# A change to a kernel

A Trainium2 kernel in Tile. Each change is traced through the code before it is run; then its result is given, and at the end why.

## The inputs

From the reference program:

~~~python
D_MODEL = 1024
BATCH = 1
SEQ = 256
DEPTH = 2
HEAD_DIM = 64
N_HEADS = D_MODEL // HEAD_DIM
D_MIX = N_HEADS * HEAD_DIM
H_A = N_HEADS // 2
H_B = N_HEADS - H_A
H_C = N_HEADS // 2
H_D = N_HEADS - H_C
D_FF = 256 * ((8 * D_MODEL + 3 * 256 - 1) // (3 * 256))
FFN_RES_WEIGHT = 0.5
Q_BLOCK = 128
MOBA_BLOCK = 256
MOBA_TOPK = 3
MOBA_Q_BLOCK = 64
DILATED_BRANCHES = ((128, 1), (512, 4), (2048, 16))
ROPE_THETA = 10000.0
RMS_EPS = 1e-6
N_EVEN = (DEPTH + 1) // 2
N_ODD = DEPTH // 2
kernel_name = 'hybrid_sb_moba_fox_dilated_macaron'
_drawn_inputs = setup_inputs
def setup_inputs(seed: int = 0) -> dict:
    key = jax.random.key(seed)
    ks = jax.random.split(key, 20)
    def normal(k, shape, scale):
        return jax.random.normal(k, shape, jnp.float32) * scale
    def gain(k, shape):
        return 1.0 + 0.02 * jax.random.normal(k, shape, jnp.float32)
    return {
        'x': normal(ks[0], (BATCH, SEQ, D_MODEL), 1.0),
        'norm_ffn1': gain(ks[1], (DEPTH, D_MODEL)),
        'ffn1_w_gate': normal(ks[2], (DEPTH, D_MODEL, D_FF), D_MODEL ** -0.5),
        'ffn1_w_up': normal(ks[3], (DEPTH, D_MODEL, D_FF), D_MODEL ** -0.5),
        'ffn1_w_down': normal(ks[4], (DEPTH, D_FF, D_MODEL), D_FF ** -0.5),
        'norm_mix': gain(ks[5], (DEPTH, D_MODEL)),
        'w_in_ab': normal(ks[6], (N_EVEN, D_MODEL, 3 * D_MIX), D_MODEL ** -0.5),
        'g_q_b': gain(ks[7], (N_EVEN, HEAD_DIM)),
        'g_k_b': gain(ks[8], (N_EVEN, HEAD_DIM)),
        'w_in_cd': normal(ks[9], (N_ODD, D_MODEL, 3 * D_MIX + H_C), D_MODEL ** -0.5),
        'b_f': normal(ks[10], (N_ODD, H_C), 0.1),
        'g_q_c': gain(ks[11], (N_ODD, HEAD_DIM)),
        'g_k_c': gain(ks[12], (N_ODD, HEAD_DIM)),
        'g_q_d': gain(ks[13], (N_ODD, HEAD_DIM)),
        'g_k_d': gain(ks[14], (N_ODD, HEAD_DIM)),
        'w_out': normal(ks[15], (DEPTH, D_MIX, D_MODEL), D_MIX ** -0.5),
        'norm_ffn2': gain(ks[16], (DEPTH, D_MODEL)),
        'ffn2_w_gate': normal(ks[17], (DEPTH, D_MODEL, D_FF), D_MODEL ** -0.5),
        'ffn2_w_up': normal(ks[18], (DEPTH, D_MODEL, D_FF), D_MODEL ** -0.5),
        'ffn2_w_down': normal(ks[19], (DEPTH, D_FF, D_MODEL), D_FF ** -0.5),
    }
def setup_inputs(seed=0):
    import zlib
    import numpy as np
    out = dict(_drawn_inputs(seed))
    spreads = {}
    factors = {'norm_ffn1': 4.433,
     'norm_mix': 3.46,
     'g_q_b': 8.0,
     'g_k_b': 8.0,
     'b_f': 6.388,
     'g_q_c': 21.405,
     'g_k_c': 22.801,
     'g_q_d': 8.0,
     'g_k_d': 8.0,
     'norm_ffn2': 5.673}
    for name, (base, spread) in spreads.items():
        noise = np.random.default_rng([zlib.crc32(name.encode()), seed]).standard_normal(out[name].shape)
        drawn = base * np.exp(spread * noise) if base else spread * noise
        out[name] = __import__('jax').numpy.asarray(drawn.astype(out[name].dtype))
    for name, factor in factors.items():
        out[name] = (out[name] * factor).astype(out[name].dtype)
    return out
~~~

## The kernel

This version passes the check below.

~~~python
import numpy as np
from contextlib import ExitStack
import concourse.bass as bass
import concourse.tile as tile
from concourse import mybir
from concourse._compat import with_exitstack
F32 = mybir.dt.float32
F32R = mybir.dt.float32r
BF = mybir.dt.bfloat16
AF = mybir.ActivationFunctionType
ALU = mybir.AluOpType
AX = mybir.AxisListType
PE = mybir.EngineType.PE
P = 128
TAIL = 3
LEAD_R, LEAD_N, LEAD_F, OVER = 9.0, 5.5, 8.0, 10
LEAD_X = ((1.7, 1.7), (1.7, 3.0))
LEAD_0 = 3.0
PACE = ((2.4, 2.4), (2.6, 2.4))
D = 1024
KT = D // P
DFF = 2816
FT = DFF // P
SEQ = 256
HD = 64
EPS = 1e-6
NEG = -3.0e38
_CONST_COLS = {}
def _host_consts():
    r = np.arange(P)
    row, col = r[:, None], r[None, :]
    parts = {}
    parts["ident"] = np.eye(P)
    d_off = P + row - col
    d_dia = row - col
    def weight(d):
        w = (d <= 128) * 1.0 + (d % 4 == 0) + (d % 16 == 0)
        return np.where(d >= 0, w, 0.0)
    one = np.ones((P, P))
    parts["neg_d"] = np.where(weight(d_off) == 0, NEG, 0.0)
    parts["neg_q"] = np.where(col > row, NEG, 0.0)
    parts["neg_t"] = np.where(row >= col, NEG, 0.0)
    parts["le"] = np.where(row <= col, 1.0, 0.0)
    parts["w_dil"] = np.concatenate([weight(d_dia), weight(d_off), weight(d_dia)], axis=1)
    parts["suf"] = np.where(row > col, -1.0, 0.0)
    parts["nones"] = -one
    inv = np.float32(1.0) / (np.float32(10000.0) ** (np.arange(0, HD, 2, dtype=np.float32) / np.float32(HD)))
    ang = np.arange(SEQ, dtype=np.float32)[:, None] * inv[None, :]
    c, s = np.cos(ang), np.sin(ang)
    cc = np.concatenate([c, c], axis=1).reshape(2, P, HD).transpose(1, 0, 2).reshape(P, 2 * HD)
    ss = np.concatenate([-s, s], axis=1).reshape(2, P, HD).transpose(1, 0, 2).reshape(P, 2 * HD)
    parts["cc"] = cc
    parts["ss"] = ss
    o = 0
    for n, a in parts.items():
        _CONST_COLS[n] = (o, a.shape[1])
        o += a.shape[1]
    return np.concatenate([a.astype(np.float32) for a in parts.values()], axis=1)
_CONSTS = _host_consts()
def bcast_rows(ap, offset, n):
    return bass.AP(tensor=ap.tensor, offset=ap.offset + offset, ap=[[0, P], [1, n]])
class Weave:
    def __init__(self):
        self.t = 0.0
        self.tasks = []
    def spawn(self, gen, delay=0.0):
        task = [self.t + delay, gen, False]
        self.tasks.append(task)
        return task
    def _run(self, task):
        try:
            task[0] = self.t + next(task[1])
        except StopIteration:
            task[2] = True
            self.tasks.remove(task)
    def poll(self):
        while self.tasks:
            task = min(self.tasks, key=lambda k: k[0])
            if task[0] > self.t:
                return
            self._run(task)
    def join(self, *tasks):
        while not all(k[2] for k in tasks):
            task = min(self.tasks, key=lambda k: k[0])
            self.t = max(self.t, task[0])
            self._run(task)
@with_exitstack
def trunk(ctx, tc, a, out):
    nc = tc.nc
    const = ctx.enter_context(tc.tile_pool(name="const", bufs=1))
    keep = ctx.enter_context(tc.tile_pool(name="keep", bufs=1))
    raw_p = ctx.enter_context(tc.tile_pool(name="raw", bufs=3))
    spl_p = ctx.enter_context(tc.tile_pool(name="spl", bufs=9))
    gain_p = ctx.enter_context(tc.tile_pool(name="gain", bufs=1))
    xpool = ctx.enter_context(tc.tile_pool(name="xp", bufs=1))
    small = ctx.enter_context(tc.tile_pool(name="small", bufs=4))
    psum = ctx.enter_context(tc.tile_pool(name="psum", bufs=2, space=bass.MemoryType.PSUM))
    ctx.enter_context(tc.manual_schedule(engines={PE}))
    pe = Weave()
    seen = {}
    def nm(s):
        seen[s] = seen.get(s, 0) + 1
        return f"{s}_{seen[s]}"
    def bank(tag, bufs):
        return psum.tile([P, 512], F32, tag=tag, bufs=bufs, name=nm(tag))
    def acc():
        return bank("acc", 3)
    def obank():
        return bank("o", 1)
    def zbank():
        return bank("z", 2)
    def tbank():
        return bank("t", 2)
    def mm(o, lhsT, rhs, start, stop=True):
        n = int(np.prod(rhs.shape[1:]))
        nc.tensor.matmul(o, lhsT, rhs, start=start, stop=stop, skip_group_check=True)
        pe.t += max(0.107, n * (4 if rhs.dtype == F32 else 1) / 2400)
    def mm3(ps, xh, xl, wh, wl, first, last):
        mm(ps, xh, wh, first, False)
        mm(ps, xh, wl, False, False)
        mm(ps, xl, wh, False, last)
    def transposes(src, n):
        tb = tbank()
        for j in range(n):
            nc.tensor.transpose(tb[:, j * P:(j + 1) * P], src[:, j * P:(j + 1) * P], ident)
            pe.t += 0.107
        return tb
    x = [keep.tile([P, D], F32, name=f"x{t}") for t in range(2)]
    ident = const.tile([P, P], F32, name="ident")
    ones = const.tile([P, P], F32, name="ones")
    mhalf = const.tile([P, 16], F32, name="mhalf")
    nc.gpsimd.memset(ones, 1.0)
    nc.gpsimd.memset(mhalf, -0.5)
    def load_x(t):
        nc.sync.dma_start(x[t], a["x"][0, t * P:(t + 1) * P, :])
    def load_gain(src, layer, queue=nc.scalar):
        g = gain_p.tile([P, D], F32, tag="gain", name=nm("gain"))
        queue.dma_start(g, bcast_rows(src, layer * D, D))
        return g
    identb = const.tile([P, P], BF, name="identb")
    negb = const.tile([P, 3, P], BF, name="negb")
    late = {}
    def load_consts():
        c0 = _CONST_COLS["le"][0]
        cst = const.tile([P, _CONSTS.shape[1] - c0], F32, name="cst")
        nc.sync.dma_start(cst, a["consts"][:, c0:])
        tmp = raw_p.tile([P, c0 - P], F32, tag="raw", name="tmp")
        nc.sync.dma_start(tmp, a["consts"][:, P:c0])
        nc.gpsimd.tensor_copy(identb, ident)
        nc.gpsimd.tensor_copy(negb.rearrange("p a b -> p (a b)"), tmp[:, 0:3 * P])
        late["cst"] = cst, c0
    def cv(n):
        o, w = _CONST_COLS[n]
        cst, c0 = late["cst"]
        return cst[:, o - c0:o - c0 + w]
    def rpow(ss, n, width):
        m = small.tile([P, width], F32, tag=f"ms{width}", name=nm("ms"))
        nc.vector.tensor_scalar(m, ss, 1.0 / n, EPS, op0=ALU.mult, op1=ALU.add)
        r = small.tile([P, width], F32, tag=f"rp{width}", name=nm("rp"))
        nc.gpsimd.tensor_tensor(r, m, mhalf[:, :width], op=ALU.pow)
        return r
    first_units = []
    def unit(src, shape):
        w = raw_p.tile([P, *shape], F32, tag="raw", name=nm("raw"))
        n = shape[0] // 2
        if first_units:
            for i in range(2):
                nc.sync.dma_start(w[:, i * n:(i + 1) * n], src[:, i * n:(i + 1) * n])
            first_units.pop()()
        else:
            nc.sync.dma_start(w, src)
        parts = []
        for i in range(2):
            wi = w[:, i * n:(i + 1) * n]
            hi = spl_p.tile([P, n, shape[1]], F32R, tag="hi", name=nm("hi"))
            lo = spl_p.tile([P, n, shape[1]], F32R, tag="lo", name=nm("lo"))
            nc.scalar.copy(hi, wi)
            nc.vector.tensor_sub(lo, wi, hi.bitcast(F32))
            parts.append((hi, lo))
        return lambda k: tuple(v[:, k % n] for v in parts[k // n])
    def col_units(src, c0, width):
        per = 4 if width == 512 else 8
        us = [unit(src[k0 * P:(k0 + per) * P, c0:c0 + width].rearrange("(k p) n -> p k n", p=P), [per, width])
              for k0 in range(0, KT, per)]
        return lambda k: us[k // per](k % per)
    def split_evac(ps, hi, lo, n):
        v = ps[:, :n * P].rearrange("p (c t) -> p c t", t=P)
        nc.scalar.copy(hi, v)
        nc.vector.tensor_sub(lo, v, hi.bitcast(F32))
    def residual(ps, t, h, scale):
        sl = slice(h * 512, (h + 1) * 512)
        nc.vector.scalar_tensor_tensor(x[t][:, sl], ps, scale, x[t][:, sl], op0=ALU.mult, op1=ALU.add)
    class Normed:
        def __init__(self, g):
            self.hi, self.lo = [xpool.tile([P, KT, SEQ], F32R, tag=f"xt{i}", name=nm("xt")) for i in range(2)]
            self.rb = xpool.tile([P, SEQ], F32, tag="rb", bufs=2, name=nm("rb"))
            self.g, self.r, self.ready, self.rdone, self.xg = g, [None, None], [[], []], [None, None], [[], []]
        def start(self, t, h, ps=None, scale=1.0, lead=None, gain=None):
            self.ready[t].append(pe.spawn(self.transpose(t, h, ps, scale, lead or LEAD_X[t][h], gain)))
        def transpose(self, t, h, ps, scale, lead, gain):
            tk, sl, kk = slice(t * P, (t + 1) * P), slice(h * 512, (h + 1) * 512), slice(4 * h, 4 * h + 4)
            if ps is not None:
                residual(ps, t, h, scale)
            xg = xpool.tile([P, 512], F32, tag="xg", bufs=2, name=nm("xg"))
            nc.vector.tensor_mul(xg, x[t][:, sl], self.g[:, sl] if gain is None else gain)
            self.xg[t].append(xg)
            yield lead
            split_evac(transposes(xg, 4), self.hi[:, kk, tk], self.lo[:, kk, tk], 4)
            if h == 1:
                self.rdone[t] = pe.spawn(self.inverse(t, self.xg[t]))
        def inverse(self, t, junk):
            sq = small.tile([P, 2], F32, tag="sq", name=nm("sq"))
            for h in range(2):
                nc.scalar.activation(junk[h], x[t][:, h * 512:(h + 1) * 512], AF.Square, accum_out=sq[:, h:h + 1])
            ss = small.tile([P, 1], F32, tag="ss", name=nm("ss"))
            nc.vector.tensor_add(ss, sq[:, 0:1], sq[:, 1:2])
            self.r[t] = rpow(ss, D, 1)
            diag = xpool.tile([P, P], F32, tag="diag", name=nm("diag"))
            nc.gpsimd.tensor_mul(diag, ident, self.r[t].to_broadcast([P, P]))
            yield 5.0
            tb = tbank()
            mm(tb[:, :P], ones, diag, True)
            nc.scalar.copy(self.rb[:, t * P:(t + 1) * P], tb[:, :P])
    def token_major(xt, src, c0, new, done):
        w = col_units(src, c0, 512)
        for t in range(2):
            pe.join(*xt.ready[t])
            tk = slice(t * P, (t + 1) * P)
            ps = new()
            for k in range(KT):
                wh, wl = w(k)
                mm3(ps, xt.hi[:, k, tk], xt.lo[:, k, tk], wh, wl, k == 0, k == KT - 1)
                pe.poll()
            done(t, ps)
    def feature_major(xt, src, c0, width, new, done):
        w = col_units(src, c0, width)
        pe.join(*xt.rdone)
        for f in range(width // P):
            if f % 2 == 0:
                ps = new()
            pf = ps[:, (f % 2) * SEQ:(f % 2 + 1) * SEQ]
            fc = slice(f * P, (f + 1) * P)
            for k in range(KT):
                wh, wl = w(k)
                mm(pf, wh[:, fc], xt.hi[:, k], k == 0, False)
                mm(pf, wh[:, fc], xt.lo[:, k], False, False)
                mm(pf, wl[:, fc], xt.hi[:, k], False, k == KT - 1)
                pe.poll()
            if f % 2 == 1:
                done(f // 2, ps)
    def row_gemm(lhs, src, row0, tail, n_units, done):
        pss = {}
        units = []
        def run(u, t, hs):
            for k in range(2):
                hi, lo = units[u](k)
                kk = 2 * u + k
                for h in hs:
                    if (t, h) not in pss:
                        pss[t, h] = obank() if (t, h) == (1, 1) else acc()
                    mm3(pss[t, h], lhs(t, 0, kk), lhs(t, 1, kk), hi[:, h * 512:(h + 1) * 512],
                        lo[:, h * 512:(h + 1) * 512], kk == 0, kk == 2 * n_units - 1)
                    pe.poll()
        for u in range(n_units):
            r0 = row0 + 2 * u * P
            units.append(unit(src[r0:r0 + 2 * P, :].rearrange("(k p) n -> p k n", p=P), [2, D]))
            if u < n_units - tail:
                run(u, 0, (0, 1))
                run(u, 1, (0, 1))
        for t in range(2):
            for h in range(2):
                for u in range(n_units - tail, n_units):
                    run(u, t, (h,))
                done(t, h, pss[t, h])
    def ffn(layer, wg, wu, wd, xt, done):
        with tc.tile_pool(name=nm("ffn"), bufs=1) as fp:
            hh = fp.tile([P, FT, SEQ], F32R, name=nm("hh"))
            hl = fp.tile([P, FT, SEQ], F32R, name=nm("hl"))
            sg, first = {}, []
            def new(tag, bufs):
                return fp.tile([P, 512], F32, tag=tag, bufs=bufs, name=nm(tag))
            def gate0(t, pg):
                pe.join(xt.rdone[t]) if xt.r[t] is None else None
                sg[t] = new("sg", 3)
                nc.scalar.activation(sg[t], pg, AF.Silu, scale=xt.r[t])
            def up0(t, pu):
                first.append(pe.spawn(hidden0(t, pu)))
            def hidden0(t, pu):
                h = new("h", 2)
                nc.vector.tensor_mul(h, pu, sg[t])
                yield 1.2
                tb = transposes(h, 4)
                split_evac(tb, hh[:, 0:4, t * P:(t + 1) * P], hl[:, 0:4, t * P:(t + 1) * P], 4)
            token_major(xt, wg[layer], 0, acc, gate0)
            token_major(xt, wu[layer], 0, zbank, up0)
            two = lambda v: v.rearrange("p (f t) -> p f t", t=SEQ)
            rb2 = xt.rb.unsqueeze(1).to_broadcast([P, 2, SEQ])
            for c0 in range(512, DFF, 512):
                width = min(512, DFF - c0)
                def gate(i, pg):
                    sg[i] = new("sg", 3)
                    nc.vector.tensor_mul(two(sg[i]), two(pg), rb2)
                    nc.scalar.activation(sg[i], sg[i], AF.Silu)
                def up(i, pu):
                    h = new("h", 2)
                    nc.vector.tensor_mul(h, pu, sg[i])
                    ft = slice(c0 // P + 2 * i, c0 // P + 2 * i + 2)
                    nc.scalar.copy(hh[:, ft], two(h))
                    nc.vector.tensor_sub(hl[:, ft], two(h), hh[:, ft].bitcast(F32))
                feature_major(xt, wg[layer], c0, width, acc, gate)
                feature_major(xt, wu[layer], c0, width, zbank, up)
            half = []
            for t in range(2):
                half.append(small.tile([P, 1], F32, tag="half", bufs=2, name=nm("half")))
                nc.gpsimd.tensor_scalar(half[t], xt.r[t], 0.5, 0.0, op0=ALU.mult, op1=ALU.add)
            pe.join(*first)
            row_gemm(lambda t, i, k: (hh, hl)[i][:, k, t * P:(t + 1) * P], wd[layer], 0, TAIL, FT // 2,
                     lambda t, h, ps: done(t, h, ps, half[t]))
    def mix(layer, xt, done):
        with tc.tile_pool(name=nm("mix"), bufs=1) as mp:
            _mix(mp, layer, xt, done)
    def _mix(mp, layer, xt, done):
        def new(tag, width=512, bufs=2, dt=F32):
            return mp.tile([P, width], dt, tag=tag, bufs=bufs, name=nm(tag))
        def heads(v):
            return v.rearrange("p (h d) -> p h d", d=HD)
        def over_heads(v, n=8):
            return v.unsqueeze(1).to_broadcast([P, n, v.shape[-1]])
        def half_swap(fn):
            for i in range(2):
                fn(slice(32 * i, 32 * i + 32), slice(32 - 32 * i, 64 - 32 * i))
        def head_gain(src, rope, scale):
            if not rope:
                gp = mp.tile([P, 1], F32, name=nm("hg"))
                for i in range(2):
                    nc.scalar.dma_start(gp[i * HD:(i + 1) * HD], src.rearrange("o d -> d o"))
                if scale != 1.0:
                    nc.gpsimd.tensor_scalar(gp, gp, scale, 0.0, op0=ALU.mult, op1=ALU.add)
                return gp
            g = mp.tile([P, HD], F32, name=nm("hg"))
            nc.scalar.dma_start(g, bcast_rows(src, 0, HD))
            if scale != 1.0:
                nc.gpsimd.tensor_scalar(g, g, scale, 0.0, op0=ALU.mult, op1=ALU.add)
            gc = mp.tile([P, 2, HD], F32, name=nm("gc"))
            gs = mp.tile([P, 2, HD], F32, name=nm("gs"))
            cc = cv("cc").rearrange("p (t d) -> p t d", d=HD)
            ss = cv("ss").rearrange("p (t d) -> p t d", d=HD)
            for t in range(2):
                nc.gpsimd.tensor_mul(gc[:, t], cc[:, t], g)
                half_swap(lambda u, v: nc.gpsimd.tensor_mul(gs[:, t, u], ss[:, t, u], g[:, v]))
            return gc, gs
        def project_v(c0):
            vs = [None, None]
            def take(t, ps):
                vs[t] = new(f"v{t}")
                nc.scalar.activation(vs[t], ps, AF.Copy, scale=xt.r[t])
            token_major(xt, w, c0, acc, take)
            return vs
        def project_plain(c0, scale, tag):
            qT = mp.tile([P, 4, SEQ], F32, tag=tag, bufs=2, name=nm(tag))
            feature_major(xt, w, c0, 512, acc, lambda i, ps: nc.vector.scalar_tensor_tensor(
                qT[:, 2 * i:2 * i + 2], ps.rearrange("p (f t) -> p f t", t=SEQ), scale,
                xt.rb.unsqueeze(1).to_broadcast([P, 2, SEQ]), op0=ALU.mult, op1=ALU.mult))
            return qT, []
        def project_norm(c0, g, tag):
            qT = mp.tile([P, 4, SEQ], F32, tag=tag, bufs=2, name=nm(tag))
            tasks = []
            rope = isinstance(g, tuple)
            def norm(t, ps):
                sq = new("sq")
                nc.scalar.activation(sq, ps, AF.Square, scale=xt.r[t])
                ss = small.tile([P, 8], F32, tag="hss", name=nm("hss"))
                nc.vector.tensor_reduce(ss, heads(sq), axis=AX.X, op=ALU.add)
                r = rpow(ss, HD, 8)
                qn = new("qn")
                nc.vector.scalar_tensor_tensor(heads(qn), heads(ps), xt.r[t],
                                               r.unsqueeze(2).to_broadcast([P, 8, HD]), op0=ALU.mult, op1=ALU.mult)
                if rope:
                    gc, gs = g
                    o, sw = new("qs"), new("sq")
                    half_swap(lambda u, v: nc.gpsimd.tensor_mul(
                        heads(sw)[:, :, u], heads(qn)[:, :, v], over_heads(gs[:, t, u])))
                    nc.vector.tensor_mul(heads(o), heads(qn), over_heads(gc[:, t]))
                    nc.vector.tensor_add(o, o, sw)
                    yield LEAD_R
                else:
                    o = qn
                    yield LEAD_N
                tb = transposes(o, 4)
                nc.scalar.activation(qT[:, :, t * P:(t + 1) * P], tb.rearrange("p (c t) -> p c t", t=P), AF.Copy,
                                     scale=1.0 if rope else g)
            token_major(xt, w, c0, acc, lambda t, ps: tasks.append(pe.spawn(norm(t, ps))))
            return qT, tasks
        def forget():
            ck = mp.tile([P, 4, SEQ], F32R, name="ck")
            cq = mp.tile([P, 4, SEQ], F32R, name="cq")
            wf = raw_p.tile([P, KT, P], F32, tag="raw", name="wf")
            nc.gpsimd.memset(wf, 0.0)
            nc.scalar.dma_start(wf[:, :, 0:8], w[:, 3072:3080].rearrange("(k p) n -> p k n", p=P))
            bf = mp.tile([8, 1], F32, name="bf")
            nc.scalar.dma_start(bf, a["b_f"].rearrange("o h -> h o"))
            wfh = spl_p.tile([P, KT, P], F32R, tag="hi", name="wfh")
            wfl = spl_p.tile([P, KT, P], F32R, tag="lo", name="wfl")
            nc.scalar.copy(wfh, wf)
            nc.vector.tensor_sub(wfl, wf, wfh.bitcast(F32))
            pe.join(*xt.rdone)
            ps = tbank()
            for k in range(KT):
                mm(ps[:, :SEQ], wfh[:, k], xt.hi[:, k], k == 0, False)
                mm(ps[:, :SEQ], wfh[:, k], xt.lo[:, k], False, False)
                mm(ps[:, :SEQ], wfl[:, k], xt.hi[:, k], False, k == KT - 1)
            def rest():
                y = mp.tile([8, SEQ], F32, tag="t1", bufs=3, name="lgy")
                e = mp.tile([8, SEQ], F32, tag="t1", bufs=3, name="lge")
                nc.vector.tensor_mul(y, ps[:8, :SEQ], xt.rb[:8])
                nc.vector.tensor_scalar(y, y, bf, None, op0=ALU.add)
                nc.scalar.activation(e, y, AF.Abs)
                nc.scalar.activation(e, e, AF.Exp, scale=-1.0)
                nc.scalar.activation(e, e, AF.Ln, bias=1.0)
                nc.vector.scalar_tensor_tensor(y, y, 0.0, e, op0=ALU.min, op1=ALU.subtract)
                yield LEAD_F
                tb = tbank()
                for t in range(2):
                    nc.tensor.transpose(tb[:, 8 * t:8 * t + 8], y[:, t * P:(t + 1) * P], ident[:8, :8])
                lg = mp.tile([P, 2, 8], F32, name="lg")
                nc.vector.tensor_copy(lg, tb[:, 0:16].rearrange("p (t h) -> p t h", h=8))
                yield 1.0
                tb = tbank()
                mm(tb[:8, 0:P], lg[:, 0], cv("le"), True)
                mm(tb[:8, P:SEQ], lg[:, 1], cv("le"), False)
                mm(tb[:8, P:SEQ], lg[:, 0], ones, False)
                ch = mp.tile([8, SEQ], F32R, tag="t1", bufs=3, name="ch")
                cl = raw_p.tile([8, 4, SEQ], F32, tag="raw", name="cl")
                nc.vector.tensor_copy(ch, tb[:8, :SEQ])
                nc.vector.tensor_copy(cl[:, 2], ch.bitcast(F32))
                nc.vector.tensor_sub(cl[:, 3], tb[:8, :SEQ], cl[:, 2])
                nc.vector.tensor_scalar_mul(cl[:, 0:2], cl[:, 2:4], -1.0)
                rows = raw_p.tile([P, 2, 4, SEQ], F32, tag="raw", name="rows")
                nc.gpsimd.memset(rows, 0.0)
                for s in range(2):
                    b0 = s * HD
                    nc.gpsimd.memset(rows[b0:b0 + 4], 1.0)
                    for i in range(2):
                        for j in range(2):
                            nc.sync.dma_start(rows[b0 + 2 * i + j:b0 + 2 * i + j + 1, i],
                                              cl[s::2, 2 * i + j])
                for i, dst in enumerate((ck, cq)):
                    nc.scalar.copy(dst, rows[:, i])
            return (ck, cq), [pe.spawn(rest())]
        class Group:
            def __init__(self, kind, q, k, vs, lf, after, pace, other=None):
                self.kind, self.q, self.k, self.vs, self.lf = kind, q, k, vs, lf
                self.z, self.pT, self.ls, self.oT = {}, {}, {}, {}
                self.issued = 0
                self.task = pe.spawn(self.run(after, pace, other))
            def run(self, after, pace, other):
                while not (all(k[2] for k in after) and (other is None or other.issued >= OVER)):
                    yield 0.2
                yield 0.6
                a_, b_ = (self.stick_a, self.stick_b) if self.kind == "stick" else (self.soft_a, self.soft_b)
                for i in range(8 + 4):
                    if 0 <= i - 2 < 8:
                        b_(i - 2)
                    if i < 8:
                        a_(i)
                    self.issued += 1
                    if 0 <= i - 3 < 8:
                        self.c(i - 3)
                    if i in (7, 11):
                        yield 0.9
                        self.out(i // 8)
                    if i < 11:
                        yield pace
            def pair(self, h):
                return h // 2, slice((h % 2) * HD, (h % 2) * HD + HD)
            def mask(self, z, i):
                zd = z.rearrange("p (b c) -> p b c", c=256)[:, :, 0:P]
                mm(zd, identb, negb[:, i:i + 1].to_broadcast([P, 2, P]), False)
            def stick_a(self, h):
                p, s = self.pair(h)
                z = zbank()
                n = 384
                mm(z[:, 0:256], self.k[s, p, 0:P], self.q[s, p, :], True)
                mm(z[:, 256:n], self.k[s, p, P:], self.q[s, p, P:], False)
                self.mask(z, 2)
                t1, sp, ls = new("t1", n, 3), new("sp", n), new("ls", n)
                nc.scalar.activation(t1, z[:, :n], AF.Abs)
                nc.scalar.activation(t1, t1, AF.Exp, scale=-1.0)
                nc.scalar.activation(t1, t1, AF.Ln, bias=1.0)
                nc.vector.scalar_tensor_tensor(sp, z[:, :n], 0.0, t1, op0=ALU.max, op1=ALU.add)
                nc.vector.scalar_tensor_tensor(ls, z[:, :n], 0.0, t1, op0=ALU.min, op1=ALU.subtract)
                self.z[h] = sp, ls
            def stick_b(self, h):
                sp, ls = self.z.pop(h)
                b = tbank()
                mm(b[:, 0:256], cv("suf"), sp[:, 0:256], True)
                mm(b[:, 128:256], cv("nones"), sp[:, 256:384], False)
                mm(b[:, 256:384], cv("suf"), sp[:, 256:384], False)
                nc.vector.tensor_add(ls, ls, b[:, :384])
                pT = self.pT[h] = new("pT", 384, 4)
                nc.scalar.activation(pT, ls, AF.Exp)
            def soft_a(self, h):
                p, s = self.pair(h)
                z = zbank()
                mm(z[:, 128:384], self.q[s, p, P:], self.k[s, p, :], True)
                mm(z[:, 0:128], self.q[s, p, 0:P], self.k[s, p, 0:P], False)
                if self.lf:
                    ck, cq = self.lf
                    mm(z[:, 128:384], cq[s, p, P:], ck[s, p], False)
                    mm(z[:, 0:128], cq[s, p, 0:P], ck[s, p, 0:P], False)
                if self.kind == "dil":
                    mm(z[:, 128:384], identb, negb[:, 0:2], False)
                    mm(z[:, 0:128], identb, negb[:, 1], False)
                else:
                    self.mask(z, 1)
                if h % 4 == 0:
                    self.ls[h // 4] = small.tile([P, 2, 4], F32, tag="ls4", bufs=4, name=nm("ls4"))
                m = small.tile([P, 2], F32, tag="mx", name=nm("mx"))
                l = small.tile([P, 2], F32, tag="l", name=nm("l"))
                pr = new("t1", 384, 3)
                for i, r in enumerate((slice(0, 128), slice(128, 384))):
                    nc.vector.tensor_reduce(m[:, i:i + 1], z[:, r], axis=AX.X, op=ALU.max, negate=True)
                    if self.kind == "dil":
                        nc.scalar.activation(pr[:, r], z[:, r], AF.Exp, bias=m[:, i:i + 1])
                        nc.vector.scalar_tensor_tensor(pr[:, r], pr[:, r], 1.0, cv("w_dil")[:, r], op0=ALU.mult,
                                                       op1=ALU.mult, accum_out=l[:, i:i + 1])
                    else:
                        nc.scalar.activation(pr[:, r], z[:, r], AF.Exp, bias=m[:, i:i + 1],
                                             accum_out=l[:, i:i + 1])
                nc.vector.reciprocal(self.ls[h // 4][:, :, h % 4], l)
                self.z[h] = pr
            def soft_b(self, h):
                tb = transposes(self.z.pop(h), 3)
                pT = self.pT[h] = new("pT", 384, 4)
                nc.vector.tensor_copy(pT, tb[:, :384])
            def c(self, h):
                if h % 4 == 0:
                    self.ob = obank()
                pT, ob, j, vh = self.pT.pop(h), self.ob, h % 4, slice(h * HD, (h + 1) * HD)
                o0, o1 = ob[:, j * HD:(j + 1) * HD], ob[:, 256 + j * HD:256 + (j + 1) * HD]
                mm(o0, pT[:, 0:P], self.vs[0][:, vh], j == 0)
                mm(o1, pT[:, P:2 * P], self.vs[0][:, vh], False)
                mm(o1, pT[:, 2 * P:], self.vs[1][:, vh], False)
                if j == 3:
                    o = self.o = new("o")
                    if self.kind == "stick":
                        nc.scalar.copy(o, ob)
                    else:
                        by = lambda v: v.rearrange("p (t h d) -> p t h d", t=2, d=HD)
                        nc.vector.tensor_mul(by(o), by(ob),
                                             self.ls[h // 4].unsqueeze(3).to_broadcast([P, 2, 4, HD]))
            def out(self, half):
                tb = transposes(self.o, 4)
                hi = mp.tile([P, 4, P], F32R, tag="oh", bufs=2, name=nm("oh"))
                lo = mp.tile([P, 4, P], F32R, tag="ol", bufs=2, name=nm("ol"))
                split_evac(tb, hi, lo, 4)
                self.oT[half] = hi, lo
            def lhs(self, t, i, k):
                return self.oT[k // 2][i][:, 2 * t + k % 2]
        def out_rows(lhs, src, r0):
            for h in range(2):
                us = unit(src[r0:r0 + 512, h * 512:(h + 1) * 512].rearrange("(k p) n -> p k n", p=P), [4, 512])
                for t in range(2):
                    ps = acc()
                    for k in range(4):
                        mm3(ps, lhs(t, 0, k), lhs(t, 1, k), *us(k), k == 0, k == 3)
                        pe.poll()
                    residual(ps, t, h, 1.0)
        ca, cb = 0, 512
        lf, lt = None, []
        if layer == 0:
            w = a["w_in_ab"][0]
            gq, gk = head_gain(a["g_q_b"], True, 0.125), head_gain(a["g_k_b"], True, 1.0)
        else:
            w = a["w_in_cd"][0]
            gq, gk = head_gain(a["g_q_d"], True, 0.125), head_gain(a["g_k_d"], True, 1.0)
            gq1, gk1 = head_gain(a["g_q_c"], False, 0.125), head_gain(a["g_k_c"], False, 1.0)
        q2, tq = project_norm(cb, gq, "qT")
        k2, tk = project_norm(D + cb, gk, "kT")
        v2 = project_v(2 * D + cb)
        tc.keep_in_program_order(nc.scalar.preload_act_table_set("natural_log_exp_and_others"))
        first = Group("soft" if layer == 0 else "dil", q2, k2, v2, None, tq + tk, PACE[layer][0])
        if layer == 0:
            q1, tq = project_plain(ca, 0.125, "qT")
            k1, tk = project_plain(D + ca, 1.0, "kT")
        else:
            lf, lt = forget()
            q1, tq = project_norm(ca, gq1, "qT")
            k1, tk = project_norm(D + ca, gk1, "kT")
        v1 = project_v(2 * D + ca)
        second = Group("stick" if layer == 0 else "soft", q1, k1, v1, lf, tq + tk + lt, PACE[layer][1], first)
        pe.join(first.task)
        out_rows(first.lhs, a["w_out"][layer], cb)
        pe.join(second.task)
        row_gemm(second.lhs, a["w_out"][layer], ca, 2, 2, lambda t, h, ps: done(t, h, ps, 1.0))
    grow = raw_p.tile([1, D], F32, tag="raw", name="grow")
    nc.scalar.dma_start(grow, a["norm_ffn1"][0:1, :])
    load_x(0)
    nc.scalar.dma_start(ident, a["consts"][:, 0:P])
    g0 = gain_p.tile([P, D], F32, tag="gain", name="g0")
    gb = [acc(), acc()]
    for h in range(2):
        mm(gb[h], ones[0:1, :], grow[:, h * 512:(h + 1) * 512], True)
        nc.scalar.copy(g0[:, h * 512:(h + 1) * 512], gb[h])
    xt = Normed(g0)
    def second_tile():
        load_x(1)
        for h in range(2):
            xt.start(1, h, lead=LEAD_0)
    for h in range(2):
        xt.start(0, h, gain=gb[h])
    first_units.extend([lambda: None, second_tile])
    def finish(t, h, ps, scale):
        sl = slice(h * 512, (h + 1) * 512)
        residual(ps, t, h, scale)
        nc.sync.dma_start(out[0, t * P:(t + 1) * P, sl], x[t][:, sl])
    for layer in range(2):
        nxt = Normed(load_gain(a["norm_mix"], layer))
        ffn(layer, a["ffn1_w_gate"], a["ffn1_w_up"], a["ffn1_w_down"], xt, nxt.start)
        if layer == 0:
            load_consts()
        xt = nxt
        nxt = Normed(load_gain(a["norm_ffn2"], layer))
        mix(layer, xt, nxt.start)
        xt = nxt
        if layer == 0:
            nxt = Normed(load_gain(a["norm_ffn1"], 1))
        ffn(layer, a["ffn2_w_gate"], a["ffn2_w_up"], a["ffn2_w_down"], xt, nxt.start if layer == 0 else finish)
        xt = nxt
_INS = ["x", "norm_ffn1", "ffn1_w_gate", "ffn1_w_up", "ffn1_w_down", "norm_mix", "w_in_ab", "g_q_b", "g_k_b",
        "w_in_cd", "b_f", "g_q_c", "g_k_c", "g_q_d", "g_k_d", "w_out", "norm_ffn2", "ffn2_w_gate", "ffn2_w_up",
        "ffn2_w_down"]
def kernel(**inputs):
    import concourse.bacc as _bacc
    from concourse.bass_utils import run_bass_kernel_spmd as _run
    nc = _bacc.Bacc("TRN2", target_bir_lowering=False, num_devices=1)
    arrays, args = {}, {}
    for name in _INS + ["consts"]:
        v = _CONSTS if name == "consts" else np.asarray(inputs[name])
        v = np.ascontiguousarray(v)
        arrays[f"in_{name}"] = v
        args[name] = nc.dram_tensor(f"in_{name}", v.shape, mybir.dt.from_np(v.dtype), kind="ExternalInput").ap()
    out = nc.dram_tensor("out_x", (1, SEQ, D), F32, kind="ExternalOutput").ap()
    with tile.TileContext(nc, schedule_with_timeline_sim=True) as tc:
        trunk(tc, args, out)
    r = _run(nc, [arrays], core_ids=[0])
    return r.results[0]["out_x"]
~~~

## The check

Each version is built for the chip and then run in the instruction-level simulator with its race detector on. The run must end, and the outputs must be finite and agree with the reference within bounds. A version can fail by a data race, a semaphore race, a deadlock, NaN or inf, wrong values, a read of memory that it has not written, or a refusal by the build. The simulator fills memory that was never written with NaN and refuses most reads of bytes that still belong to an earlier tile. Tile gives a tile its slot at its first write; tiles of one tag take their slots in the order in which the code first writes them, while other ready work may be reordered; a deadlock over slots is found when the kernel is built.

## Change 1, to the kernel above

~~~diff
--- before.py
+++ after.py
@@ -94,6 +94,7 @@
     gain_p = ctx.enter_context(tc.tile_pool(name="gain", bufs=1))
     xpool = ctx.enter_context(tc.tile_pool(name="xp", bufs=1))
     small = ctx.enter_context(tc.tile_pool(name="small", bufs=4))
+    hgp = ctx.enter_context(tc.tile_pool(name="hg", bufs=1))
     psum = ctx.enter_context(tc.tile_pool(name="psum", bufs=2, space=bass.MemoryType.PSUM))
     ctx.enter_context(tc.manual_schedule(engines={PE}))
     pe = Weave()
@@ -272,7 +273,7 @@
                 for u in range(n_units - tail, n_units):
                     run(u, t, (h,))
                 done(t, h, pss[t, h])
-    def ffn(layer, wg, wu, wd, xt, done):
+    def ffn(layer, wg, wu, wd, xt, done, between=None):
         with tc.tile_pool(name=nm("ffn"), bufs=1) as fp:
             hh = fp.tile([P, FT, SEQ], F32R, name=nm("hh"))
             hl = fp.tile([P, FT, SEQ], F32R, name=nm("hl"))
@@ -309,6 +310,8 @@
                     nc.vector.tensor_sub(hl[:, ft], two(h), hh[:, ft].bitcast(F32))
                 feature_major(xt, wg[layer], c0, width, acc, gate)
                 feature_major(xt, wu[layer], c0, width, zbank, up)
+            if between is not None:
+                between()
             half = []
             for t in range(2):
                 half.append(small.tile([P, 1], F32, tag="half", bufs=2, name=nm("half")))
@@ -316,39 +319,44 @@
             pe.join(*first)
             row_gemm(lambda t, i, k: (hh, hl)[i][:, k, t * P:(t + 1) * P], wd[layer], 0, TAIL, FT // 2,
                      lambda t, h, ps: done(t, h, ps, half[t]))
-    def mix(layer, xt, done):
+    def half_swap(fn):
+        for i in range(2):
+            fn(slice(32 * i, 32 * i + 32), slice(32 - 32 * i, 64 - 32 * i))
+    def head_gain(src, rope, scale, i=0):
+        if not rope:
+            gp = hgp.tile([P, 1], F32, name=nm("hg"))
+            for i in range(2):
+                nc.scalar.dma_start(gp[i * HD:(i + 1) * HD], src.rearrange("o d -> d o"))
+            if scale != 1.0:
+                nc.gpsimd.tensor_scalar(gp, gp, scale, 0.0, op0=ALU.mult, op1=ALU.add)
+            return gp
+        g = hgp.tile([P, HD], F32, tag=f"g{i}", name=nm("hg"))
+        nc.scalar.dma_start(g, bcast_rows(src, 0, HD))
+        if scale != 1.0:
+            nc.gpsimd.tensor_scalar(g, g, scale, 0.0, op0=ALU.mult, op1=ALU.add)
+        gc = hgp.tile([P, 2, HD], F32, tag=f"gc{i}", name=nm("gc"))
+        gs = hgp.tile([P, 2, HD], F32, tag=f"gs{i}", name=nm("gs"))
+        cc = cv("cc").rearrange("p (t d) -> p t d", d=HD)
+        ss = cv("ss").rearrange("p (t d) -> p t d", d=HD)
+        for t in range(2):
+            nc.gpsimd.tensor_mul(gc[:, t], cc[:, t], g)
+            half_swap(lambda u, v: nc.gpsimd.tensor_mul(gs[:, t, u], ss[:, t, u], g[:, v]))
+        return gc, gs
+    def mix_gains(layer):
+        if layer == 0:
+            return [(head_gain(a["g_q_b"], True, 0.125), head_gain(a["g_k_b"], True, 1.0, 1))]
+        return [(head_gain(a["g_q_d"], True, 0.125), head_gain(a["g_k_d"], True, 1.0, 1)),
+                (head_gain(a["g_q_c"], False, 0.125), head_gain(a["g_k_c"], False, 1.0))]
+    def mix(layer, xt, gains, done):
         with tc.tile_pool(name=nm("mix"), bufs=1) as mp:
-            _mix(mp, layer, xt, done)
-    def _mix(mp, layer, xt, done):
+            _mix(mp, layer, xt, gains, done)
+    def _mix(mp, layer, xt, gains, done):
         def new(tag, width=512, bufs=2, dt=F32):
             return mp.tile([P, width], dt, tag=tag, bufs=bufs, name=nm(tag))
         def heads(v):
             return v.rearrange("p (h d) -> p h d", d=HD)
         def over_heads(v, n=8):
             return v.unsqueeze(1).to_broadcast([P, n, v.shape[-1]])
-        def half_swap(fn):
-            for i in range(2):
-                fn(slice(32 * i, 32 * i + 32), slice(32 - 32 * i, 64 - 32 * i))
-        def head_gain(src, rope, scale):
-            if not rope:
-                gp = mp.tile([P, 1], F32, name=nm("hg"))
-                for i in range(2):
-                    nc.scalar.dma_start(gp[i * HD:(i + 1) * HD], src.rearrange("o d -> d o"))
-                if scale != 1.0:
-                    nc.gpsimd.tensor_scalar(gp, gp, scale, 0.0, op0=ALU.mult, op1=ALU.add)
-                return gp
-            g = mp.tile([P, HD], F32, name=nm("hg"))
-            nc.scalar.dma_start(g, bcast_rows(src, 0, HD))
-            if scale != 1.0:
-                nc.gpsimd.tensor_scalar(g, g, scale, 0.0, op0=ALU.mult, op1=ALU.add)
-            gc = mp.tile([P, 2, HD], F32, name=nm("gc"))
-            gs = mp.tile([P, 2, HD], F32, name=nm("gs"))
-            cc = cv("cc").rearrange("p (t d) -> p t d", d=HD)
-            ss = cv("ss").rearrange("p (t d) -> p t d", d=HD)
-            for t in range(2):
-                nc.gpsimd.tensor_mul(gc[:, t], cc[:, t], g)
-                half_swap(lambda u, v: nc.gpsimd.tensor_mul(gs[:, t, u], ss[:, t, u], g[:, v]))
-            return gc, gs
         def project_v(c0):
             vs = [None, None]
             def take(t, ps):
@@ -568,13 +576,10 @@
                     residual(ps, t, h, 1.0)
         ca, cb = 0, 512
         lf, lt = None, []
-        if layer == 0:
-            w = a["w_in_ab"][0]
-            gq, gk = head_gain(a["g_q_b"], True, 0.125), head_gain(a["g_k_b"], True, 1.0)
-        else:
-            w = a["w_in_cd"][0]
-            gq, gk = head_gain(a["g_q_d"], True, 0.125), head_gain(a["g_k_d"], True, 1.0)
-            gq1, gk1 = head_gain(a["g_q_c"], False, 0.125), head_gain(a["g_k_c"], False, 1.0)
+        w = a["w_in_ab" if layer == 0 else "w_in_cd"][0]
+        gq, gk = gains[0]
+        if layer == 1:
+            gq1, gk1 = gains[1]
         q2, tq = project_norm(cb, gq, "qT")
         k2, tk = project_norm(D + cb, gk, "kT")
         v2 = project_v(2 * D + cb)
@@ -616,12 +621,15 @@
         nc.sync.dma_start(out[0, t * P:(t + 1) * P, sl], x[t][:, sl])
     for layer in range(2):
         nxt = Normed(load_gain(a["norm_mix"], layer))
-        ffn(layer, a["ffn1_w_gate"], a["ffn1_w_up"], a["ffn1_w_down"], xt, nxt.start)
-        if layer == 0:
-            load_consts()
+        gains = []
+        def between():
+            if layer == 0:
+                load_consts()
+            gains.extend(mix_gains(layer))
+        ffn(layer, a["ffn1_w_gate"], a["ffn1_w_up"], a["ffn1_w_down"], xt, nxt.start, between)
         xt = nxt
         nxt = Normed(load_gain(a["norm_ffn2"], layer))
-        mix(layer, xt, nxt.start)
+        mix(layer, xt, gains, nxt.start)
         xt = nxt
         if layer == 0:
             nxt = Normed(load_gain(a["norm_ffn1"], 1))
~~~

### Trace

Step 1. The hunks, in order.
- A pool `hgp` (SBUF, `bufs=1`) is opened after `small`, before `psum`.
- `ffn` gains `between=None`.
- `between()` is called after the last `feature_major` and before the `half` tiles and `row_gemm`.
- `half_swap` and `head_gain` move from `_mix` to `trunk`. Their tiles come from `hgp`, under tags `g0/g1`, `gc0/gc1`, `gs0/gs1`; the plain `gp` tiles have no tag.
- `mix_gains(layer)` builds the pairs; `mix` and `_mix` take `gains`.
- `_mix` picks `w` by one expression and unpacks `gains[0]`, and for layer 1 `gains[1]`.
- The layer loop defines `between`, which runs `load_consts()` for layer 0 and then `gains.extend(mix_gains(layer))`.

Step 2. Names and binding. `between` reads `layer` and `gains` of the loop; it is called inside the same iteration, so layer 0 sees 0 and layer 1 sees 1. `gains` is a fresh list each time and is extended before `mix(layer, xt, gains, nxt.start)`. Layer 0 gives one pair, and `gains[1]` is only read under `if layer == 1`. `norm` inside `_mix` still calls `half_swap`, now found in `trunk`. `w` is still a local of `_mix` before `project_norm` or `forget` uses it. The second `ffn` call leaves `between` as None.

Step 3. Is `cv("cc")` called before the constants exist? In layer 0 `between` runs `load_consts()` first, which sets `late["cst"]` and issues the DMA that writes `cst`. `head_gain` then reads `cc` and `ss` from that tile, a dependency Tile records. In layer 1 the entry remains. Constants `identb`, `negb` and `suf` are read only in `mix`, later than before relative to their writes.

Step 4. Do two live gain tiles share a slot? Query: `i=0`, tags `g0, gc0, gs0`. Key: the fourth argument is 1, tags `g1, gc1, gs1`. They are separate. Layer 1 calls with `g_q_d` (i=0) and `g_k_d` (i=1), reusing the layer 0 slots. The last readers of layer 0's `gc0` and `gs0` are in the `norm` generators, `over_heads(gs[:, t, u])` and `over_heads(gc[:, t])`. Those tasks are `tq + tk`, awaited by `Group.run`, and `pe.join(first.task)` ends before `mix` 0 returns. All readers are therefore traced before layer 1's first write, and the release needs no later instruction.

Step 5. The untagged `gp` tiles: `gq1` and `gk1` are both live in a `bufs=1` pool. If the default tag were the variable name, they would share one slot. The printed passing version already held two `gc` tiles live, both from the same source line in a `bufs=1` pool with distinct names, and needed both in `project_norm` for q and k. The slot therefore likely follows the name from `nm`, which differs for each call. The two `gp` tiles get separate slots. The inner `for i in range(2)` overwrites the parameter `i`, but that branch returns without using it as a tag.

Step 6. Which bytes does `gp` cover? The halves `gp[0:64]` and `gp[64:128]` are both written by DMA, then read whole. `g` is written over 128 rows by `bcast_rows(src, 0, HD)`. `gc[:, t]` is written for t=0,1; `gs[:, t, u]` for u = 0:32 and 32:64. Nothing is left unwritten. GpSimd touches only SBUF here.

Step 7. Space. `hgp` at its largest: 2*(256+512+512) = 2560, plus two `gp` at 32 each, 2624 bytes.
- Common: const 512+512+64+256+768+4096 = 6208; keep 8192; raw 3*8192 = 24576; spl 18*4096 = 73728; gain 4096; xp 16384+2048+4096+512 = 23040; small: ten tags with 4 buffers and `half` with 2, at 32 bytes, 1344. Sum 141184.
- During `ffn`: hh and hl 45056, sg 6144, h 4096, together 55296. With `hgp`: 199104, against about 208 KiB = 212992.
- During layer 1 `mix`: v 8192, qT/kT 16384, sq/qn/qs 12288, ck/cq 8192, t1 4608, pT 6144, o 4096, oh/ol 8192, lg 64, bf 32, sum 68192. With `hgp`: 212000, only 992 below. The old `mp` held the same 2560+64 bytes, so this peak is unchanged by the move.
- Layer 0 `mix` has sp and ls (6144) in place of ck, cq, lg, bf, and is lower.

Step 8. Is allocating in an outer pool while the `ffn` pool is open a problem? `cst` comes from `const` and gains from `hgp` inside the `with`. The `half` tiles of `small`, and the `hi`/`lo` tiles of `spl`, are already first made inside that same `with`, so outer pools do grow there.

Step 9. Raw rotation. In layer 0 `tmp` (1536 bytes) now follows the last up unit and precedes the eleven down units, over 3 slots. `tmp` waits for an older unit's `scalar.copy` and `tensor_sub`, which wait for `spl` slots freed by gate/up matmuls already issued on PE. Its own readers are `gpsimd.tensor_copy(negb…)`, needing only `tmp`. For `tmp`'s slot, the next down units wait for that copy at most. Does GpSimd wait for a down matmul ahead of it? The prior GpSimd work is `rpow` and `diag`, whose results `pe.join(*xt.rdone)` already needed. `half` needs `xt.r[t]`, also already made. No cycle forms.

Step 10. PE order. `between` emits no PE instruction and does not change `pe.t`; `pe.join(*first)` and `row_gemm` follow as before. PSUM banks keep their sequence and their start flags.

Step 11. DMA hazards. The `g` load on the scalar queue is followed, for the query, by an in-place GpSimd multiply and then by reads on GpSimd. The Trainium skill (DMA page) says data is landed only at the full completion count; Tile derives such waits from tile accesses, and each of these accesses goes through tile views. Slot reuse of `g0` in layer 1 waits for layer 0's GpSimd reads, likewise recorded.

Step 12. Values. Scales stay 0.125 for queries and 1.0 for keys; `g_q_d/g_k_d` go to the first pair and `g_q_c/g_k_c` to the second, matching the unpacking. Numbers are unaltered.

Step 13. Weighing. No fault was found. The riskiest new access is layer 1's write into `gc0`/`gs0` while layer 0's values might still be needed; `pe.join(first.task)` together with the wait on `after` puts all those readers earlier. Second is the tight layer 1 `mix` total, which does not grow. The forecast is a pass.

Verdict before the run: it passes the check (chance of passing: 93 in 100).

### Result

The version passed the check. It also gave the right result on a Trainium2 chip.

## Why change 1 passed

A near version was refused by the build:

~~~text
ValueError: Not enough space for pool "mix_2" with 66.59375 kb per partition, max_allocated=0 in MemoryType.SB. There was 64.90625 kb per partition left
  Pool allocated at kernel.py:351
  line 653, in kernel: trunk(tc, args, out)
~~~

From that version to this one:

~~~diff
--- before.py
+++ after.py
@@ -323,5 +323,5 @@
         for i in range(2):
             fn(slice(32 * i, 32 * i + 32), slice(32 - 32 * i, 64 - 32 * i))
-    def head_gain(src, rope, scale):
+    def head_gain(src, rope, scale, i=0):
         if not rope:
             gp = hgp.tile([P, 1], F32, name=nm("hg"))
@@ -331,10 +331,10 @@
                 nc.gpsimd.tensor_scalar(gp, gp, scale, 0.0, op0=ALU.mult, op1=ALU.add)
             return gp
-        g = hgp.tile([P, HD], F32, name=nm("hg"))
+        g = hgp.tile([P, HD], F32, tag=f"g{i}", name=nm("hg"))
         nc.scalar.dma_start(g, bcast_rows(src, 0, HD))
         if scale != 1.0:
             nc.gpsimd.tensor_scalar(g, g, scale, 0.0, op0=ALU.mult, op1=ALU.add)
-        gc = hgp.tile([P, 2, HD], F32, name=nm("gc"))
-        gs = hgp.tile([P, 2, HD], F32, name=nm("gs"))
+        gc = hgp.tile([P, 2, HD], F32, tag=f"gc{i}", name=nm("gc"))
+        gs = hgp.tile([P, 2, HD], F32, tag=f"gs{i}", name=nm("gs"))
         cc = cv("cc").rearrange("p (t d) -> p t d", d=HD)
         ss = cv("ss").rearrange("p (t d) -> p t d", d=HD)
@@ -345,6 +345,6 @@
     def mix_gains(layer):
         if layer == 0:
-            return [(head_gain(a["g_q_b"], True, 0.125), head_gain(a["g_k_b"], True, 1.0))]
-        return [(head_gain(a["g_q_d"], True, 0.125), head_gain(a["g_k_d"], True, 1.0)),
+            return [(head_gain(a["g_q_b"], True, 0.125), head_gain(a["g_k_b"], True, 1.0, 1))]
+        return [(head_gain(a["g_q_d"], True, 0.125), head_gain(a["g_k_d"], True, 1.0, 1)),
                 (head_gain(a["g_q_c"], False, 0.125), head_gain(a["g_k_c"], False, 1.0))]
     def mix(layer, xt, gains, done):
~~~

The place most at risk was SBUF space in layer 1's mix. The pool `hgp` stays open for the whole kernel, while the old gain tiles lived in `mp` and went away with each mix.

In the near version the tiles had no tag, only fresh names from `nm`. With `bufs=1` each name kept its own bytes: layer 0's `g`, `gc`, `gs` pairs take 2560, layer 1's take another 2560, and two `gp` take 64, so 5184.

The message says `mix_2` needs 66.59375 kb (68192 bytes) with 64.90625 kb (66464) left: 1728 short. The lines with `tag=f"g{i}"`, `tag=f"gc{i}"` and `tag=f"gs{i}"` let layer 1 reuse layer 0's slots, so `hgp` falls to 2624. That frees 2560 and leaves 832 to spare.

Reuse is safe because layer 0's readers in `norm` are in `tq + tk`, which `Group.run` awaits before `pe.join(first.task)` returns. Passing 1 for the key keeps the query's and the key's live tables in separate slots. The deciding rule, that the simultaneously open pools must fit a partition, comes from the message. That untagged tiles with different names get separate slots is inferred from the code and fits these numbers.

The trace in hindsight. Step 7 decided it, with steps 4 and 5. Its 68192 for the layer 1 mix is exactly the message's 66.59375 kb.

Step 7 is false in "only 992 below": 66464 left, plus 2560 saved, minus 68192 gives 832. The trace's listed tiles leave 160 bytes unexplained against its limit of 212992; the printed lines do not show where they go.

Step 5's slot rule was inferred from two live `gc` tiles; the near version's refusal fits it. The pass settles the doubts on space, on the `raw` rotation in step 9 and on slot reuse in step 4. The chip's right result is reported separately.

To carry over. When per-layer tiles move from a pool that closes with each layer to one that stays open, count every distinct name or tag over all layers, in bytes, at the fullest later pool. Where tags make layers share slots in a `bufs=1` pool, check that tiles live together keep different tags and that the earlier layer's readers come before the next write.
